# A change to a kernel

A Trainium2 kernel in raw Bass. Each change is traced through the code before it is run; then its result is given, and at the end why.

## The inputs

From the reference program:

~~~python
D_MODEL = 1024
BATCH = 1
SEQ = 256
DEPTH = 2
GRID_W = 64
A_HEADS = 4
A_DH = 64
B_HEADS = 8
B_DH = 64
NA_MAX_ROWS = 8
NA_COLS = 16
T5_BUCKETS = 32
T5_MAX_DIST = 128
Q_BLOCK = 128
C_HEADS = 4
C_DK = 128
C_DV = 256
C_GATE_RANK = 16
C_GATE_NORM = 16.0
C_CHUNK = 64
N_GROUPS = 4
EXP_PER_GROUP = 8
N_EXPERTS = N_GROUPS * EXP_PER_GROUP
TOP_K_IN_GROUP = 2
D_EXPERT = 512
EPS = 1e-6
MIX_WIDTH = A_HEADS * 2 * A_DH + B_HEADS * B_DH
EV_IN = 3 * A_HEADS * 2 * A_DH + 3 * B_HEADS * B_DH
OD_SIZES = (C_HEADS * C_DK, C_HEADS * C_DK, C_HEADS * C_DV, C_HEADS * C_DV, C_GATE_RANK, C_GATE_RANK)
OD_IN = sum(OD_SIZES)
N_EVEN = (DEPTH + 1) // 2
N_ODD = DEPTH // 2
kernel_name = "hybrid_diffattn_natten_gla_hmoe"
_drawn_inputs = setup_inputs
def setup_inputs(seed: int = 0) -> dict:
    key = jax.random.key(seed)
    ks = jax.random.split(key, 26)
    nrm = lambda k, shape, scale: jax.random.normal(k, shape, jnp.float32) * scale
    gain = lambda k, shape: 1.0 + nrm(k, shape, 0.02)
    return {
        'x': nrm(ks[0], (BATCH, SEQ, D_MODEL), 1.0),
        't5_bias': nrm(ks[1], (T5_BUCKETS, A_HEADS), 0.5),
        'norm_mix': gain(ks[2], (DEPTH, D_MODEL)),
        'norm_ffn': gain(ks[3], (DEPTH, D_MODEL)),
        'norm_final': gain(ks[4], (D_MODEL,)),
        'ev_w_in': nrm(ks[5], (N_EVEN, D_MODEL, EV_IN), D_MODEL ** -0.5),
        'ev_lambda': nrm(ks[6], (N_EVEN, 4, A_DH), 0.1),
        'ev_subln': gain(ks[7], (N_EVEN, 2 * A_DH)),
        'ev_rpb': nrm(ks[8], (N_EVEN, B_HEADS, 2 * NA_MAX_ROWS - 1, 2 * NA_COLS - 1), 0.5),
        'ev_w_out': nrm(ks[9], (N_EVEN, MIX_WIDTH, D_MODEL), MIX_WIDTH ** -0.5),
        'od_w_in': nrm(ks[10], (N_ODD, D_MODEL, OD_IN), D_MODEL ** -0.5),
        'od_w_gk_fwd': nrm(ks[11], (N_ODD, C_GATE_RANK, C_HEADS * C_DK), C_GATE_RANK ** -0.5),
        'od_b_gk_fwd': nrm(ks[12], (N_ODD, C_HEADS * C_DK), 0.1),
        'od_w_gk_bwd': nrm(ks[13], (N_ODD, C_GATE_RANK, C_HEADS * C_DK), C_GATE_RANK ** -0.5),
        'od_b_gk_bwd': nrm(ks[14], (N_ODD, C_HEADS * C_DK), 0.1),
        'od_out_norm': gain(ks[15], (N_ODD, C_DV)),
        'od_w_out': nrm(ks[16], (N_ODD, C_HEADS * C_DV, D_MODEL), (C_HEADS * C_DV) ** -0.5),
        'moe_w_grp': nrm(ks[17], (DEPTH, D_MODEL, N_GROUPS), D_MODEL ** -0.5),
        'moe_b_grp': nrm(ks[18], (DEPTH, N_GROUPS), 0.01),
        'moe_w_exp': nrm(ks[19], (DEPTH, D_MODEL, N_EXPERTS), D_MODEL ** -0.5),
        'moe_b_exp': nrm(ks[20], (DEPTH, N_EXPERTS), 0.01),
        'moe_w_gate': nrm(ks[21], (DEPTH, N_EXPERTS, D_MODEL, D_EXPERT), D_MODEL ** -0.5),
        'moe_w_up': nrm(ks[22], (DEPTH, N_EXPERTS, D_MODEL, D_EXPERT), D_MODEL ** -0.5),
        'moe_w_down': nrm(ks[23], (DEPTH, N_EXPERTS, D_EXPERT, D_MODEL), D_EXPERT ** -0.5),
    }
def setup_inputs(seed=0):
    import zlib
    import numpy as np
    out = dict(_drawn_inputs(seed))
    spreads = {}
    factors = {'norm_final': 2.869, 'od_b_gk_fwd': 2.71, 'od_out_norm': 3.193, 'moe_b_exp': 3.342}
    for name, (base, spread) in spreads.items():
        noise = np.random.default_rng([zlib.crc32(name.encode()), seed]).standard_normal(out[name].shape)
        drawn = base * np.exp(spread * noise) if base else spread * noise
        out[name] = __import__('jax').numpy.asarray(drawn.astype(out[name].dtype))
    for name, factor in factors.items():
        out[name] = (out[name] * factor).astype(out[name].dtype)
    return out
~~~

## The kernel

This version passes the check below. Parts that the changes do not touch are left out, as marked.

~~~python
from contextlib import ExitStack
import math
import concourse.bass as bass
import numpy as np
from concourse import mybir
OUTS = ["out"]
P = 128
F32 = mybir.dt.float32
I32 = mybir.dt.int32
ALU = mybir.AluOpType
ACT = mybir.ActivationFunctionType
AX_X = mybir.AxisListType.X
SEQ, D = 256, 1024
# ... lines 14 to 16 left out
HALF = 512
# ... lines 18 to 21 left out
ROWS = SEQ // GRID_W
# ... lines 23 to 25 left out
C_HEADS, C_DK, C_DV, C_RANK, C_CHUNK = 4, 128, 256, 16, 64
# ... lines 27 to 49 left out
UNIT = 8 * HALF
IN_UNITS = 6
LOW = 2 * UNIT
ARENA = 4 * UNIT + LOW
SCRATCH = 1024
PARAMS = 5 * KT + 75
C_IDENT, C_TRIF, C_TRIB, C_RANKU, C_ONES, C_IOTA, C_CMASK, C_FALL, C_END = np.cumsum(
# ... lines 57 to 60 left out
BLOCK_W = 16
# ... lines 62 to 82 left out
    parts = []
# ... lines 84 to 95 left out
    at = P - 1 + np.arange(3 * P)[None, :] - np.arange(P)[:, None]
    return np.ascontiguousarray(np.asarray(t5_bias)[bucket[at]].transpose(0, 2, 1))
def window_bias(rpb):
    keys = column_order().reshape(4, 4 * BLOCK_W)
# ... lines 100 to 103 left out
        for rows, blocks in ((slice(0, EDGE_Q), (2 * t, 2 * t + 1)), (slice(EDGE_Q, P), (2, 1))):
# ... lines 105 to 117 left out
    parts = [blocks(mix[0]), blocks(ffn[0]), blocks(mix[1]), blocks(ffn[1]),
             np.broadcast_to(bias, (P, 72)), np.asarray(a["od_out_norm"]).reshape(2, P).T, np.asarray(a["ev_subln"]).reshape(1, P).T,
             blocks(a["norm_final"])]
    return np.ascontiguousarray(np.concatenate(parts, axis=1))
# ... lines 122 to 131 left out
    for m, at in enumerate((0, 32)):
# ... lines 133 to 142 left out
def build(nc, A, out):
    ctx = ExitStack()
    with ctx:
        def sb(name, shape, dt=F32):
            return ctx.enter_context(nc.sbuf_tensor("sb_" + name, shape, dt))
        def sem(name):
            return ctx.enter_context(nc.semaphore(name))
        ctx.enter_context(nc.allow_non_contiguous_dma(reason="small strided constants"))
        x = sb("x", [P, TILES, D])
        hn = sb("hn", [P, TILES, D])
# ... lines 153 to 156 left out
        weights = sb("weights", [P, IN_UNITS * UNIT + ARENA])
# ... lines 158 to 160 left out
        psum = ctx.enter_context(nc.psum_tensor("psum", [P, 8, HALF], F32))
        unit = [weights[:, u * UNIT:(u + 1) * UNIT] for u in range(IN_UNITS + 3)]
        SLOT = {"gate": 0, "up": 3, "down": 6}
        arena = weights[:, IN_UNITS * UNIT:]
# ... lines 165 to 173 left out
        before = cst[:, C_RANKU:C_RANKU + 128]
# ... lines 175 to 187 left out
        rrms = tiny(10)
# ... lines 189 to 201 left out
        qkT = carve(16 * SEQ).rearrange("p (b t) -> p b t", b=16)
        V0 = carve(TILES * D).rearrange("p (t n) -> p t n", t=TILES)
        biasA = carve(A_HEADS * 3 * P).rearrange("p (h c) -> p h c", h=A_HEADS)
# ... lines 205 to 211 stand in the diff
        pr = carve(2 * HALF).rearrange("p (b n) -> p b n", b=2)
        prT = carve(2 * SEQ).rearrange("p (b n) -> p b n", b=2)
# ... lines 214 to 217 left out
        inv_row = [carve(SEQ)]
# ... lines 219 to 230 left out
        kT = carve(C_HEADS * SEQ).rearrange("p (h t) -> p h t", h=C_HEADS)
# ... lines 232 to 315 left out
        inv_done = sem("inv_done")
# ... lines 317 to 323 left out
        proj_psum = sem("proj_psum")
        block_sums, product_psum = sem("block_sums"), sem("product_psum")
        part_read, block_done = sem("part_read"), sem("block_done")
        proj0_done = sem("proj0_done")
# ... lines 328 to 334 left out
        proj1_done, sg_done = sem("proj1_done"), sem("sg_done")
# ... lines 336 to 377 left out
        GATHER_BANKS = (7, 5, 6, 7)
        PAIR_GATHER_BANKS = (7, 5, 6, 4)
# ... lines 380 to 388 left out
            return 4 * n + n // 2
        def x_blocks(t, r):
# ... lines 391 to 410 stand in the diff
        def sum_column(w, j):
            if w < GATES:
                return weight_sum(w, 1)[:, j]
            if w == GATES:
# ... lines 415 to 421 stand in the diff
            at = (2 * (h % 2) + t) * P
            return psum[:, 6 + h // 2, at:at + P]
        MAIN_COLS = (slice(0, EDGE), slice(GRID_W - EDGE, GRID_W))
# ... lines 425 to 440 left out
        block = ctx.enter_context(nc.Block())
# ... lines 442 to 593 left out
        def _(gp):
            gp.memset(warm, 1.0).then_inc(gp_done, 1)
            gp.memset(dif[:, 0, 0:P], 0.0).then_inc(gp_done, 1)
            def made(ins, count):
                ins.then_inc(block_sums, 1)
                gp.wait_ge(block_sums, count)
            def sum_rows(layer, before):
                gp.wait_ge(hT_done, stages(2 * layer) + 4)
                s1, s2, s3, s4 = (row_sum(layer, i) for i in range(4))
                made(gp.tensor_tensor(s1, token_block(1, 0), token_block(1, 1), ALU.add), before + 1)
                made(gp.tensor_tensor(s2, s1, token_block(0, 0), ALU.subtract), before + 2)
                made(gp.tensor_tensor(s3, token_block(0, 0), token_block(1, 0), ALU.subtract), before + 3)
# ... lines 606 to 620 stand in the diff
                block = weight_block(BY_BLOCKS[w][1], kh, n)
                return block if w == GATES else block.rearrange("p (a b) n -> p a b n", a=2)
            def gate_sum(w):
                t2 = weight_sum(w, 1)
                return t2.rearrange("p (j n) -> p j n", j=4) if w == GATES else t2.rearrange("p a (b n) -> p a b n", b=2)
            def sum_gates(w):
# ... lines 627 to 633 stand in the diff
                b11, b21, b22 = gate_blocks(w, 0, 0), gate_blocks(w, 1, 0), gate_blocks(w, 1, 1)
                gp.wait_ge(product_psum, 6 * w + 1)
                made(gp.tensor_tensor(b11, b22, gate_sum(w), ALU.subtract), SUM_MADE[w]["t1"])
                gp.wait_ge(product_psum, 6 * w + 2)
# ... lines 638 to 644 stand in the diff
                gp.tensor_tensor(wr[:, l], wr[:, l], gain[:, 2 * l + 1].unsqueeze(2).to_broadcast([P, KT, 36]),
                                 ALU.mult).then_inc(wr_scaled, 1)
# ... lines 647 to 667 stand in the diff
        def _(act):
            act.dma_start(lead[:, 0:PARAMS + P], A["lead"]).then_inc(lead_loaded, 16)
# ... lines 670 to 699 left out
            def square_roots(n, t):
                i = TILES * n + t
                act.wait_ge(ms_done, i + 1)
                if n % 2 and t:
                    act.wait_ge(sumsq_done, stages(n) + 5)
                    nc.scalar.activation(rms[:, i:i + 1], sumsq_last[:, n // 2:n // 2 + 1], ACT.Sqrt,
                                         bias=ms_part[:, i:i + 1], scale=1.0 / D).then_inc(rms_done, 1)
                    return
                nc.scalar.activation(rms[:, i:i + 1], rms[:, i:i + 1], ACT.Sqrt).then_inc(rms_done, 1)
            def take_part(w, i):
                layer = BY_BLOCKS[w][0]
                act.wait_ge(product_psum, 6 * w + (1, 3, 4)[i])
                if i == 0:
                    act.wait_ge(inv_done, 2 * layer + 2)
# ... lines 714 to 730 stand in the diff
                    act.wait_ge(sc_done, u + 1)
                    if u >= 2:
# ... lines 733 to 781 left out
            def mixer1():
# ... lines 783 to 785 left out
                for c in range(4):
                    act.wait_ge(labs_done, c + 1)
                    nc.scalar.activation(lgtmp[:, c], lgtmp[:, c], ACT.Exp, scale=-1.0).then_inc(lexp_done, 1)
# ... lines 789 to 804 stand in the diff
                                         ACT.Copy).then_inc(prT_done, 1)
# ... lines 806 to 812 stand in the diff
                                             accum_out=oss1[:, 4 * t + h:4 * t + h + 1]).then_inc(oss_done, 1)
                def roots(i):
# ... lines 815 to 817 left out
                def gate_row(w):
                    act.wait_ge(block_done, blocks_before(w) + 3)
                    g = sg1[:, 0, (w - GATES) * HALF:(w - GATES + 1) * HALF]
                    nc.scalar.activation(g, g, ACT.Silu).then_inc(sg_done, 1)
                def gate_block(w):
                    act.wait_ge(block_done, blocks_before(w) + 2)
                    g = sg1[:, 1, (w - GATES) * HALF + SEQ:(w - GATES + 1) * HALF]
                    nc.scalar.activation(g, g, ACT.Silu).then_inc(sg_done, 1)
                def gate_last(w):
                    act.wait_ge(proj_psum, 2 * IN_UNITS + 2 * BY_BLOCKS[w][1] + 2)
                    i = 2 * TILES + 1
                    at = (w - GATES) * HALF
                    nc.scalar.activation(sg1[:, 1, at:at + SEQ], psum[:, BLOCK_BANKS[w][0], 0:SEQ], ACT.Silu,
# ... lines 831 to 851 stand in the diff
                squares(C_HEADS - 1)
                roots(2)
            def gates_turned(s, group, rows):
                act.wait_ge(s.gselT_psum, group + 1)
                n_t = HALF if rows == ROUND_SLOTS else SEQ
                nc.scalar.activation(gselT.rearrange("p h t -> p (h t)")[0:rows, 0:n_t], psum[0:rows, 7, 0:n_t],
                                     ACT.Copy).then_inc(s.gselT_done, 1)
            def expert_round(s, n, group=None, rows=ROUND_SLOTS, first=False):
# ... lines 860 to 864 left out
                nc.scalar.activation(hidT[:, 0:FT * rows], psum[:, 4, 0:FT * rows], ACT.Copy).then_inc(s.hidT_done, 1)
                act.wait_ge(s.y0_psum, n + 1)
                nc.scalar.activation(ysel[0:rows, 0:HALF], psum[0:rows, 2], ACT.Copy).then_inc(s.y0_done, 1)
# ... lines 868 to 904 left out
        def _(dve):
            def chained(ins, wait=True, count=[0]):
                count[0] += 1
                ins.then_inc(dve_chain, 1)
                if wait:
                    dve.wait_ge(dve_chain, count[0])
            def unchained(ins):
                chained(ins, False)
            def mean_square(n, t):
# ... lines 914 to 916 left out
                part, last = ms_part[:, i:i + 1], sumsq[:, first + 1:first + 2]
# ... lines 918 to 920 left out
                dst = part if n % 2 and t else rms[:, i:i + 1]
# ... lines 922 to 944 left out
            def gains(layer):
                n = 2 * layer
                for k, (t, r) in enumerate(halves_in(n)):
                    dve.wait_ge(hT_psum, stages(n) + k + 1)
                    nc.vector.tensor_tensor(hT[:, 4 * r:4 * r + 4, t * P:(t + 1) * P],
                                            psum[:, 2 * r + t].rearrange("p (j t) -> p j t", j=4),
                                            gain[:, n, 4 * r:4 * r + 4].unsqueeze(2).to_broadcast([P, 4, P]),
# ... lines 952 to 958 stand in the diff
                values = sg1 if w >= GATES else V1 if layer else V0
                at = ((c - (4 if w >= GATES else 2)) * 2 + n) * SEQ
                dst = values[:, t, at:at + SEQ]
                by = rrms[:, TILES * 2 * layer + t:TILES * 2 * layer + t + 1]
                if i < 3:
                    dve.wait_ge(product_psum, 6 * w + (2, 5, 6)[i])
                    dve.wait_ge(part_read, 3 * w + (1, 3, 2)[i])
                    if w == GATES and i == 1:
                        dve.wait_ge(block_sums, SUM_MADE[w]["t4"])
                    nc.vector.scalar_tensor_tensor(out=dst, in0=bank, scalar=by, in1=part(w, (0, 2, 1)[i]),
                                                   op0=ALU.mult, op1=ALU.add).then_inc(block_done, 1)
                else:
                    dve.wait_ge(proj_psum, 2 * IN_UNITS * layer + 2 * c + 2)
                    nc.vector.tensor_scalar(dst, bank, by, None, ALU.mult).then_inc(block_done, 1)
# ... lines 973 to 975 left out
            def mixer0():
                def projected(i):
                    dve.wait_ge(proj_psum, i + 1)
                    c, half = i // 2, i % 2
                    bank = psum[:, i % 2]
                    if c == 5:
                        nc.vector.tensor_scalar(V0[:, half, HALF:D], bank, rrmsB[:, half:half + 1], None, ALU.mult
                                                ).then_inc(proj0_done, 1)
                    elif c == 4:
                        raw = bank.rearrange("p (k r i h w) -> p k h r i w", k=2, r=ROWS, i=2, h=2)
                        inv = inv_row[0].rearrange("p (r i h w) -> p h r i w", r=ROWS, i=2, h=2)
                        for k in range(2):
                            dst = qkT[:, 12 + 2 * half + k, :].rearrange("p (h i r w) -> p h r i w", h=2, i=2, r=ROWS)
                            for h in range(2):
                                ins = nc.vector.tensor_tensor(dst[:, h], raw[:, k, h], inv[:, h], ALU.mult)
                        ins.then_inc(proj0_done, 1)
                    elif c == 3:
                        raw = bank.rearrange("p (b r w) -> p b r w", b=2, r=ROWS)
                        inv = inv_row_q.rearrange("p (r w) -> p r w", r=ROWS)
                        for at, cols in QUERY_PARTS:
                            n = ROWS * (cols.stop - cols.start)
                            dst = qkT[:, 8 + 2 * half:10 + 2 * half, at:at + n].rearrange("p b (r w) -> p b r w", r=ROWS)
                            by = inv[:, :, cols].unsqueeze(1).to_broadcast([P, 2, ROWS, cols.stop - cols.start])
                            ins = nc.vector.tensor_tensor(dst, raw[:, :, :, cols], by, ALU.mult)
                        ins.then_inc(proj0_done, 1)
                    else:
                        b = {0: 0, 1: 4}[c] + 2 * half
                        nc.vector.scalar_tensor_tensor(
                            out=qkT[:, b:b + 2, :], in0=bank.rearrange("p (b t) -> p b t", b=2),
                            scalar=A_DH ** -0.5 if c == 0 else 1.0,
                            in1=inv_row[0].unsqueeze(1).to_broadcast([P, 2, SEQ]), op0=ALU.mult, op1=ALU.mult
# ... lines 1007 to 1016 stand in the diff
                chained(nc.vector.tensor_reduce(rrmsB, spread, AX_X, ALU.add))
# ... lines 1018 to 1020 left out
                nc.vector.tensor_reduce(lamc[:, 0:2], prod, AX_X, ALU.add).then_inc(lam_sum, 1)
# ... lines 1022 to 1064 left out
                def placed_B(v):
                    dve.wait_ge(o_psum, 8 + v + 1)
                    o = psum[:, PAIR_BANKS[v], 0:SEQ].rearrange("p (t q) -> p t q", t=TILES)
                    dst = mixT[:, 4 + v].rearrange("p (r w) -> p r w", r=ROWS)
# ... lines 1069 to 1097 left out
                scale = oms[:, 8:16].rearrange("p (t h) -> p h t", t=TILES)
# ... lines 1099 to 1147 left out
            def mixer1():
# ... lines 1149 to 1157 left out
                def projected(i):
                    dve.wait_ge(proj_psum, 2 * IN_UNITS + i + 1)
                    bank = psum[:, i % 2]
                    dst = (qT, kT)[i // 2][:, 2 * (i % 2):2 * (i % 2) + 2, :]
                    nc.vector.scalar_tensor_tensor(
                        out=dst, in0=bank.rearrange("p (h t) -> p h t", h=2), scalar=C_DK ** -0.5 if i < 2 else 1.0,
                        in1=inv_row[1].unsqueeze(1).to_broadcast([P, 2, SEQ]), op0=ALU.mult, op1=ALU.mult
                        ).then_inc(proj1_done, 1)
# ... lines 1166 to 1169 left out
                projected(1)
                for c in range(4):
# ... lines 1172 to 1198 stand in the diff
                    mask = cmask.unsqueeze(1).to_broadcast([P, 2, 2, P])
                    a4 = att.rearrange("p (t m i) -> p t m i", t=2, m=2)
# ... lines 1201 to 1206 left out
                    nc.vector.tensor_tensor(attm[:, h % 3].rearrange("p (t i) -> p t i", t=2), a4[:, :, 0],
                                            a4[:, :, 1], ALU.add).then_inc(att_done, 1)
                def states(h, step):
                    dve.wait_ge(u_psum, 3 * h + step + 1)
                    for m in range(2):
# ... lines 1212 to 1214 left out
                        dst = state[:, h % 2, m, step]
# ... lines 1216 to 1221 left out
                    if step:
                        for m in range(2):
                            c = step if m == 0 else 3 - step
                            dst = state[:, h % 2, m, step]
# ... lines 1226 to 1235 left out
                def mean_squares(i):
                    dve.wait_ge(oss_done, 8 + 2 * OUT_HEADS[i].stop)
                    nc.vector.tensor_scalar(head_values(orr1, i), head_values(oss1, i), 1.0 / C_DV, EPS,
                                            ALU.mult, ALU.add).then_inc(oms_done, 1)
# ... lines 1240 to 1247 left out
                def turned(r):
                    dve.wait_ge(mixT_psum, 2 + r + 1)
                    nc.vector.tensor_tensor(mixT[:, 2 * r:2 * r + 2, :],
                                            psum[:, r].rearrange("p (v t) -> p v t", v=2),
# ... lines 1252 to 1278 stand in the diff
                divided(0)
                gated(C_HEADS - 2)
# ... lines 1281 to 1586 left out
        def _(pe):
            def mm(o, l, r, start, stop):
                return nc.tensor.matmul(o, l, r, start=start, stop=stop, skip_group_check=True)
# ... lines 1590 to 1648 left out
            def project(layer, c, i, group, step, by_token, free=None):
# ... lines 1650 to 1666 left out
                if step == 1:
                    ins.then_inc(proj_psum, 1)
            def block_product(w, i):
                layer, c = BY_BLOCKS[w]
# ... lines 1671 to 1692 stand in the diff
                    product(second, token_block(0, 1), block(1, 0), True).then_inc(product_psum, 1)
# ... lines 1694 to 1706 stand in the diff
                    product(first, row_sum(layer, 2), block(0, 1), False).then_inc(product_psum, 1)
                elif i == 5:
                    pe.wait_ge(part_read, 3 * w + 3)
                    product(second, row_sum(layer, 3), block(1, 1), False).then_inc(product_psum, 1)
                else:
                    pe.wait_ge(block_done, before + 2)
                    pe.wait_ge(block_sums, made["t4"])
                    product(first, token_block(1, 1), block(1, 0), False).then_inc(proj_psum, 2)
            def project_by_blocks(w):
                for i in range(7):
                    block_product(w, i)
# ... lines 1718 to 1745 left out
                    ins.then_inc(out_psum, 1)
            def mixer0():
# ... lines 1748 to 1764 stand in the diff
                    for m in range(2):
                        rows = slice(64 * m, 64 * m + 64)
                        ins = mm(psum[:, 2 + m, 0:SEQ], qkT[rows, b, t * P:(t + 1) * P], qkT[rows, b + 4, :],
                                 True, True)
# ... lines 1769 to 1775 stand in the diff
                    for t in range(TILES):
                        for m in range(2):
                            rows = slice(64 * m, 64 * m + 64)
# ... lines 1779 to 1794 left out
                def values(u):
                    pe.wait_ge(prT_done, u + 1)
                    h, t = u // 2, u % 2
                    for k in range(2):
                        ins = mm(head_A(h, t), prT[:, u % 2, k * P:(k + 1) * P],
                                 V0[:, k, h * P:(h + 1) * P], k == 0, k == 1)
                    ins.then_inc(o_psum, 1)
# ... lines 1802 to 1808 stand in the diff
                        for m in range(2):
                            col = HALF + (2 * v + m) * B_DH
# ... lines 1811 to 1819 left out
                def turn_mix():
                    for r in range(2):
                        pe.wait_ge(mix_done, r + 1)
                        for i in range(4):
# ... lines 1824 to 1835 stand in the diff
                    project0(6 + u // 2, u % 2)
                    if u < 8:
# ... lines 1838 to 1852 left out
            def mixer1():
                def project1(g, step):
                    c = g // 2
                    if g < 2:
                        free = None
                    else:
                        free = (proj1_done, g - 1)
                    project(1, c, g % 2, g, step, None, free)
# ... lines 1861 to 1864 left out
                def scores(h):
# ... lines 1866 to 1869 left out
                    for t in range(TILES):
                        for m in range(2):
                            ts = slice(t * P, (t + 1) * P)
# ... lines 1873 to 1913 left out
                project1(0, 0)
                project1(0, 1)
# ... lines 1916 to 1924 stand in the diff
                        for t in range(TILES):
# ... lines 1926 to 1964 stand in the diff
                pe.wait_ge(sg_done, 2 * 3)
                def turn_o1(r):
# ... lines 1967 to 2013 left out
            def gather_pair(s, gn, after, b, k):
                if b == 0:
                    pe.wait_ge(s.early_sel, 2 * k + 2 if s is main else k + 1)
                bank = PAIR_GATHER_BANKS[b]
# ... lines 2018 to 2027 left out
            def gather_round(s, gn, after, h):
                pe.wait_ge(s.sel_done, gn * 2 + 1)
                for b in range(2):
                    bank = GATHER_BANKS[2 * h + b]
# ... lines 2032 to 2273 left out
~~~

## The check

Each version is built for the chip and then run in the instruction-level simulator with its race detector on. The run must end, and the outputs must be finite and agree with the reference within bounds. A version can fail by a data race, a semaphore race, a deadlock, NaN or inf, wrong values, a read of memory that it has not written, or a refusal by the build. The simulator fills memory that was never written with NaN and refuses most reads of bytes that still belong to an earlier tile.

## Change 1, to the kernel above

~~~diff
--- before.py
+++ after.py
@@ -205,7 +205,7 @@
         B_PAIRS = B_HEADS // 2
         biasB = carve(B_HEADS * TILES * P).rearrange("p (v n) -> p v n", v=B_PAIRS)
         at = used[0]
-        block_scratch = [arena[:, at:at + 2 * D]]
+        block_scratch = [arena[:, at:at + 2 * D], arena[:, 4 * UNIT:4 * UNIT + 2 * D], hn.rearrange("p t n -> p (t n)")]
         row_sums = [arena[:, at + 2 * D:at + 4 * D]]
         parts = [arena[:, at + 4 * D:at + 4 * D + 3 * SEQ]]
         sc = carve(2 * HALF).rearrange("p (b n) -> p b n", b=2)
@@ -391,20 +391,26 @@
             if (t, r) == (1, 0):
                 return hid.rearrange("p (j t) -> p j t", j=4)
             return hT[:, 4 * r:4 * r + 4, t * P:(t + 1) * P]
-        BY_BLOCKS = ((0, 2), (1, 2), (1, 3), (1, 4), (1, 5))
-        GATES = 3
-        BLOCK_BANKS = ((2, 0), (0, 1), (1, 0), (0, 1), (1, 0))
-        SUM_MADE = (dict(t2=6, t3=7, t4=8), dict(t2=14, t3=15, t4=23), dict(t2=17, t3=18, t4=24),
-                    dict(t3=19, t2=20, t1=25, t4=26), dict(t3=21, t2=22, t1=27, t4=28))
+        BY_BLOCKS = ((0, 1), (0, 2), (1, 1), (1, 2), (1, 3), (1, 4), (1, 5))
+        TURNED = (0, 2)
+        GATES = 5
+        BLOCK_BANKS = ((3, 1), (2, 0), (0, 1), (1, 0), (0, 1), (1, 0), (0, 1))
+        SUM_MADE = (dict(t2=6, t3=7, t4=11), dict(t2=9, t3=10, t4=12),
+                    dict(t2=18, t3=19, t4=23), dict(t2=21, t3=22, t4=30), dict(t2=25, t3=26, t4=31),
+                    dict(t3=27, t2=28, t1=32, t4=33), dict(t3=34, t2=35, t1=36, t4=37))
         def blocks_before(w):
             return 4 * min(w, GATES) + 3 * max(w - GATES, 0)
         def token_block(t, kh):
             return hT[:, 4 * kh:4 * kh + 4, t * P:(t + 1) * P]
         def weight_block(c, kh, n):
             return unit[c].rearrange("p (j n) -> p j n", j=KT)[:, 4 * kh:4 * kh + 4, n * SEQ:(n + 1) * SEQ]
+        def turned_block(c, kh, n):
+            return unit[c].rearrange("p (b k m) -> p b k m", b=4, k=2)[:, 2 * n:2 * n + 2, kh]
         def row_sum(layer, i):
             return row_sums[layer][:, i * HALF:(i + 1) * HALF].rearrange("p (j t) -> p j t", j=4)
         def weight_sum(w, i):
+            if w in TURNED:
+                return block_scratch[w][:, i * D:(i + 1) * D].rearrange("p (b m) -> p b m", b=2)
             if w < GATES:
                 return block_scratch[w][:, i * D:(i + 1) * D].rearrange("p (j n) -> p j n", j=4)
             return (sg1[:, 1, :], hn[:, :, SEQ:3 * SEQ])[w - GATES]
@@ -415,7 +421,7 @@
                 return sg1[:, 1, j * SEQ:(j + 1) * SEQ]
             return hn[:, j // 2, (1 + j % 2) * SEQ:(2 + j % 2) * SEQ]
         def part(w, i):
-            return parts[(0, 1, 1, 2, 2)[w]][:, i * SEQ:(i + 1) * SEQ]
+            return parts[(0, 0, 1, 1, 1, 2, 2)[w]][:, i * SEQ:(i + 1) * SEQ]
         PROJ_UNITS = 12
         PAIR_BANKS = (2, 3, 0, 1)
         def head_A(h, t):
@@ -606,15 +612,18 @@
                 made(gp.tensor_tensor(s4, token_block(0, 1), s2, ALU.subtract), before + 4)
             def sum_weights(w):
                 layer, c = BY_BLOCKS[w]
-                b11, b12, b21, b22 = (weight_block(c, kh, n) for kh in range(2) for n in range(2))
+                block = turned_block if w in TURNED else weight_block
+                b11, b12, b21, b22 = (block(c, kh, n) for kh in range(2) for n in range(2))
                 t1, t2 = (weight_sum(w, i) for i in range(2))
                 gp.wait_ge(in_full[c], 16 * (layer + 1))
+                if w == 2:
+                    gp.wait_ge(inv_done, 4)
                 made(gp.tensor_tensor(t1, b12, b11, ALU.subtract), SUM_MADE[w]["t2"] - 1)
                 made(gp.tensor_tensor(t2, b22, t1, ALU.subtract), SUM_MADE[w]["t2"])
                 made(gp.tensor_tensor(b12, b22, b12, ALU.subtract), SUM_MADE[w]["t3"])
             def sum_last(w):
                 c = BY_BLOCKS[w][1]
-                b21, t2 = weight_block(c, 1, 0), weight_sum(w, 1)
+                b21, t2 = (turned_block if w in TURNED else weight_block)(c, 1, 0), weight_sum(w, 1)
                 gp.wait_ge(product_psum, 6 * w + 2)
                 made(gp.tensor_tensor(b21, b21, t2, ALU.subtract), SUM_MADE[w]["t4"])
             def gate_blocks(w, kh, n):
@@ -627,7 +636,7 @@
                 b11, b12, b22 = gate_blocks(w, 0, 0), gate_blocks(w, 0, 1), gate_blocks(w, 1, 1)
                 gp.wait_ge(in_full[BY_BLOCKS[w][1]], 16 * 2)
                 if w > GATES:
-                    gp.wait_ge(inv_done, 4)
+                    gp.wait_ge(product_psum, 6 * 2 + 4)
                 made(gp.tensor_tensor(b12, b22, b12, ALU.subtract), SUM_MADE[w]["t3"])
                 made(gp.tensor_tensor(gate_sum(w), b12, b11, ALU.add), SUM_MADE[w]["t2"])
             def sum_gates_last(w):
@@ -638,7 +647,9 @@
                 made(gp.tensor_tensor(b21, b21, gate_sum(w), ALU.subtract), SUM_MADE[w]["t4"])
             sum_rows(0, 0)
             sum_weights(0)
+            sum_weights(1)
             sum_last(0)
+            sum_last(1)
             gp.wait_ge(lead_loaded, 16)
             gp.wait_ge(cst_loaded, 2 * 16)
             for l in range(2):
@@ -647,21 +658,23 @@
             gp.wait_ge(wr_scaled, 2)
             for t in range(TILES):
                 rows = slice(64 * (1 - t), 64 * (2 - t))
-                gp.wait_ge(proj0_done, 9 + t)
+                gp.wait_ge(proj0_done, 7 + t)
                 if t:
                     gp.wait_ge(mid_done, t)
                 gp.tensor_copy(Vmid[rows], V0[rows, t, HALF:D]).then_inc(mid_done, 1)
             for layer in range(2):
                 if layer:
-                    sum_rows(1, 8)
-                    for w in (1, 2):
-                        sum_weights(w)
-                    for w in (3, 4):
-                        sum_gates(w)
-                    for w in (1, 2):
-                        sum_last(w)
-                    for w in (3, 4):
-                        sum_gates_last(w)
+                    sum_rows(1, 12)
+                    sum_weights(2)
+                    sum_weights(3)
+                    sum_last(2)
+                    sum_weights(4)
+                    sum_gates(5)
+                    sum_last(3)
+                    sum_last(4)
+                    sum_gates_last(5)
+                    sum_gates(6)
+                    sum_gates_last(6)
                 gp.wait_ge(up_quarter_used, 3 * layer + 2)
                 gp.memset(moe_sum[:, :, :], 0.0).then_inc(sum_cleared, 1)
         @block.scalar
@@ -714,17 +727,20 @@
                     if w:
                         act.wait_ge(block_done, blocks_before(w))
                 n = TILES * 2 * layer + (0, 0, 1)[i]
-                bank = BLOCK_BANKS[w][(0, 0, 1)[i]]
-                nc.scalar.activation(part(w, i), psum[:, bank, 0:SEQ], ACT.Copy, scale=rrms[:, n:n + 1]
-                                     ).then_inc(part_read, 1)
+                bank = psum[:, BLOCK_BANKS[w][(0, 0, 1)[i]], 0:SEQ]
+                if w in TURNED:
+                    nc.scalar.activation(part(w, i), bank, ACT.Copy).then_inc(part_read, 1)
+                else:
+                    nc.scalar.activation(part(w, i), bank, ACT.Copy, scale=rrms[:, n:n + 1]).then_inc(part_read, 1)
             def mixer0():
                 act.wait_ge(hT_done, 4)
                 for j in range(KT):
                     nc.scalar.activation(hTc[:, j].rearrange("p (c r w) -> p c r w", r=ROWS, w=BLOCK_W),
                                          hT[:, j].rearrange("p (r c w) -> p c r w", r=ROWS, w=BLOCK_W),
                                          ACT.Copy).then_inc(hTc_done, 1)
-                for i in range(3):
-                    take_part(0, i)
+                for w in range(2):
+                    for i in range(3):
+                        take_part(w, i)
                 act.wait_ge(lam_sum, 1)
                 nc.scalar.activation(lamc[:, 0:2], lamc[:, 0:2], ACT.Exp).then_inc(lam_exp, 1)
                 def probs(u):
@@ -789,16 +805,18 @@
                 for c in range(4):
                     act.wait_ge(lexp_done, c + 1)
                     nc.scalar.activation(lgtmp[:, c], lgtmp[:, c], ACT.Ln, bias=1.0).then_inc(lln_done, 1)
+                for i in range(3):
+                    take_part(2, i)
                 for h in range(C_HEADS):
                     act.wait_ge(cum_psum, h + 1)
                     b = psum[:, 4 + h].rearrange("p (m t) -> p m t", m=2)
                     nc.scalar.activation(ep[:, h], b, ACT.Exp).then_inc(exp_done, 1)
                     nc.scalar.activation(en[:, h], b, ACT.Exp, scale=-1.0).then_inc(exp_done, 1)
                     if h >= C_HEADS - 2:
-                        take_part(1, h - (C_HEADS - 2))
-                take_part(1, 2)
+                        take_part(3, h - (C_HEADS - 2))
+                take_part(3, 2)
                 for i in range(3):
-                    take_part(2, i)
+                    take_part(4, i)
                 def keys(h):
                     act.wait_ge(prT_psum, 12 + h + 1)
                     nc.scalar.activation(ktok[:, h % 2].rearrange("p t m n -> p (t m n)"), psum[:, 3],
@@ -806,7 +824,7 @@
                 def squares(h):
                     act.wait_ge(o1_psum, h + 1)
                     if h == 1:
-                        act.wait_ge(block_sums, SUM_MADE[4]["t4"])
+                        act.wait_ge(block_sums, SUM_MADE[6]["t4"])
                     for t in range(TILES):
                         nc.scalar.activation(o1[:, t, h * C_DV:(h + 1) * C_DV],
                                              psum[:, 6 + h % 2, t * C_DV:(t + 1) * C_DV], ACT.Square,
@@ -831,21 +849,21 @@
                                          scale=rrms[:, i:i + 1]).then_inc(sg_done, 1)
                 keys(0)
                 for i in range(3):
-                    take_part(3, i)
+                    take_part(5, i)
                 keys(1)
-                gate_block(3)
-                gate_row(3)
-                gate_last(3)
+                gate_block(5)
+                gate_row(5)
+                gate_last(5)
                 keys(2)
-                take_part(4, 0)
+                take_part(6, 0)
                 squares(0)
-                take_part(4, 1)
-                take_part(4, 2)
+                take_part(6, 1)
+                take_part(6, 2)
                 keys(3)
                 squares(1)
-                gate_block(4)
-                gate_row(4)
-                gate_last(4)
+                gate_block(6)
+                gate_row(6)
+                gate_last(6)
                 roots(0)
                 squares(C_HEADS - 2)
                 roots(1)
@@ -952,7 +970,26 @@
                                             ALU.mult).then_inc(hT_done, 1)
                 for t in range(TILES):
                     inverse(n, t)
+            def turned_piece(w, i):
+                layer = BY_BLOCKS[w][0]
+                t, n = ((0, 0), (1, 1), (0, 1), (1, 0))[i]
+                bank = psum[:, BLOCK_BANKS[w][(1, 0, 1, 0)[i]], 0:SEQ].rearrange("p (b t) -> p b t", b=2)
+                ts = slice(t * P, (t + 1) * P)
+                dst = kT[:, 2 * n:2 * n + 2, ts] if layer else qkT[:, 4 + 2 * n:6 + 2 * n, ts]
+                by = inv_row[layer][:, ts].unsqueeze(1).to_broadcast([P, 2, P])
+                if i < 3:
+                    dve.wait_ge(product_psum, 6 * w + (2, 5, 6)[i])
+                    dve.wait_ge(part_read, 3 * w + (1, 3, 2)[i])
+                    other = part(w, (0, 2, 1)[i]).rearrange("p (b t) -> p b t", b=2)
+                    chained(nc.vector.tensor_tensor(dst, bank, other, ALU.add))
+                    nc.vector.tensor_tensor(dst, dst, by, ALU.mult).then_inc(block_done, 1)
+                else:
+                    dve.wait_ge(proj_psum, 2 * IN_UNITS * layer + 2 * BY_BLOCKS[w][1] + 2)
+                    nc.vector.tensor_tensor(dst, bank, by, ALU.mult).then_inc(block_done, 1)
             def take_block(w, i):
+                if w in TURNED:
+                    turned_piece(w, i)
+                    return
                 layer, c = BY_BLOCKS[w]
                 t, n = ((0, 0), (1, 1), (0, 1), (1, 0))[i]
                 bank = psum[:, BLOCK_BANKS[w][(1, 0, 1, 0)[i]], 0:SEQ]
@@ -1007,10 +1044,11 @@
                             ).then_inc(proj0_done, 1)
                 take_inv_row(0)
                 chained(nc.vector.tensor_scalar(inv_row_q, inv_row[0], B_DH ** -0.5, None, ALU.mult))
-                for i in range(4):
+                for i in range(2):
                     projected(i)
-                for i in range(4):
-                    take_block(0, i)
+                for w in range(2):
+                    for i in range(4):
+                        take_block(w, i)
                 dve.wait_ge(tables_loaded, 3 * 16)
                 chained(nc.vector.tensor_tensor(spread, spread, inv_row[0].unsqueeze(1).to_broadcast([P, TILES, SEQ]),
                                                 ALU.mult))
@@ -1172,27 +1210,28 @@
                     dve.wait_ge(lmin_done, c + 1)
                     dve.wait_ge(lln_done, c + 1)
                     nc.vector.tensor_tensor(lg[:, c], lg[:, c], lgtmp[:, c], ALU.subtract).then_inc(lg_done, 1)
-                projected(2)
-                projected(3)
-                take_block(1, 0)
+                for i in range(4):
+                    take_block(2, i)
+                take_block(3, 0)
                 dve.wait_ge(exp_done, 2 * C_HEADS)
                 for m, last in ((0, C_CHUNK - 1), (1, 0)):
                     src = ep[:, :, m, :].rearrange("p h (c i) -> p h c i", i=C_CHUNK)[:, :, :, last]
                     dst = lastg[:, m]
                     chained(nc.vector.tensor_copy(dst, src))
-                dve.wait_ge(proj1_done, 4)
+                dve.wait_ge(proj1_done, 2)
+                dve.wait_ge(block_done, blocks_before(3))
                 def decayed(h):
                     for src, e in ((qT, ep), (kT, en)):
                         nc.vector.tensor_tensor(e[:, h], e[:, h], src[:, h:h + 1, :].to_broadcast([P, 2, SEQ]),
                                                 ALU.mult).then_inc(qe_done, 1)
                 decayed(0)
                 for i in range(1, 4):
-                    take_block(1, i)
-                take_block(2, 0)
+                    take_block(3, i)
+                take_block(4, 0)
                 decayed(1)
                 decayed(2)
                 for i in range(1, 4):
-                    take_block(2, i)
+                    take_block(4, i)
                 decayed(3)
                 def masked(h):
                     dve.wait_ge(sc_psum, 12 + h + 1)
@@ -1252,27 +1291,27 @@
                                             outn.unsqueeze(2).to_broadcast([P, 2, SEQ]), ALU.mult
                                             ).then_inc(mixT_done, 1)
                 masked(0)
-                take_block(3, 0)
+                take_block(5, 0)
                 states(0, 0)
                 states(0, 1)
                 masked(1)
-                take_block(3, 1)
-                take_block(3, 2)
+                take_block(5, 1)
+                take_block(5, 2)
                 states(0, 2)
                 states(1, 0)
                 masked(2)
                 states(1, 1)
-                take_block(4, 0)
+                take_block(6, 0)
                 states(1, 2)
                 gated(0)
                 states(2, 0)
                 states(2, 1)
                 masked(3)
                 states(2, 2)
-                take_block(4, 1)
+                take_block(6, 1)
                 gated(1)
                 states(3, 0)
-                take_block(4, 2)
+                take_block(6, 2)
                 states(3, 1)
                 states(3, 2)
                 mean_squares(0)
@@ -1671,22 +1710,36 @@
                 first, second = BLOCK_BANKS[w]
                 made, before = SUM_MADE[w], blocks_before(w)
                 def product(bank, rows, weights, start):
+                    if w in TURNED:
+                        for nb in range(2):
+                            for j in range(4):
+                                ins = mm(psum[:, bank, nb * P:(nb + 1) * P], weights[:, nb, j * P:(j + 1) * P], rows[:, j],
+                                         start and j == 0, j == 3)
+                        return ins
                     for j in range(4):
                         ins = mm(psum[:, bank, 0:SEQ], rows[:, j], weights(j), start and j == 0, j == 3)
                     return ins
                 def block(kh, n):
-                    return lambda j: weight_block(c, kh, n)[:, j]
+                    return turned_block(c, kh, n) if w in TURNED else lambda j: weight_block(c, kh, n)[:, j]
+                def summed(k):
+                    if w in TURNED:
+                        return weight_sum(w, k)
+                    return (lambda j: sum_column(w, j)) if k else lambda j: weight_sum(w, 0)[:, j]
                 if i == 0:
                     pe.wait_ge(in_full[c], 16 * (layer + 1))
-                    if w == 1:
-                        pe.wait_ge(proj1_done, 3)
-                    elif w:
-                        pe.wait_ge(block_done, before - (1 if w <= GATES else 0))
+                    if w == 2:
+                        pe.wait_ge(proj1_done, 1)
+                    elif w == 6:
+                        pe.wait_ge(block_done, before)
+                    elif w > 2:
+                        pe.wait_ge(block_done, before - 1)
                     product(first, token_block(0, 0), block(0, 0), True).then_inc(product_psum, 1)
                 elif i == 1:
                     if w < 2:
-                        pe.wait_ge(*((proj0_done, 3), (proj1_done, 4))[layer])
-                    elif w <= GATES:
+                        pe.wait_ge(proj0_done, 2 - w)
+                    elif w == 2:
+                        pe.wait_ge(proj1_done, 2)
+                    elif w < 6:
                         pe.wait_ge(block_done, before)
                     else:
                         pe.wait_ge(sg_done, 3)
@@ -1694,13 +1747,12 @@
                 elif i == 2:
                     pe.wait_ge(part_read, 3 * w + 1)
                     pe.wait_ge(block_sums, made["t2"])
-                    product(first, row_sum(layer, 1), lambda j: sum_column(w, j), False).then_inc(product_psum, 1)
+                    product(first, row_sum(layer, 1), summed(1), False).then_inc(product_psum, 1)
                 elif i == 3:
                     pe.wait_ge(block_done, before + 1)
                     if w >= GATES:
                         pe.wait_ge(block_sums, made["t1"])
-                    weights = block(0, 0) if w >= GATES else lambda j: weight_sum(w, 0)[:, j]
-                    product(second, row_sum(layer, 0), weights, True).then_inc(product_psum, 1)
+                    product(second, row_sum(layer, 0), block(0, 0) if w >= GATES else summed(0), True).then_inc(product_psum, 1)
                 elif i == 4:
                     pe.wait_ge(part_read, 3 * w + 2)
                     pe.wait_ge(block_sums, made["t3"])
@@ -1748,17 +1800,17 @@
                 def project0(g, step):
                     c = g // 2
                     free = None
-                    if 2 <= g < 4:
-                        free = (proj0_done, g - 1)
-                    elif g == 6:
-                        free = (block_done, 3)
-                    elif g > 6:
-                        free = (proj0_done, g - 3)
+                    if g == 6:
+                        free = (block_done, 7)
+                    elif g == 7:
+                        free = (block_done, 4)
+                    elif g > 7:
+                        free = (proj0_done, g - 5)
                     project(0, c, g % 2, g, step, column_tokens if c == 5 else None, free)
                 def scores(u):
                     if u == 0:
-                        pe.wait_ge(proj0_done, 4)
-                        pe.wait_ge(block_done, 4)
+                        pe.wait_ge(proj0_done, 2)
+                        pe.wait_ge(block_done, 8)
                     if u >= 1:
                         pe.wait_ge(sc_read, u)
                     b, t = u // 2, u % 2
@@ -1769,7 +1821,7 @@
                     ins.then_inc(sc_psum, 1)
                 def scores_B(v):
                     if v == 0:
-                        pe.wait_ge(proj0_done, 8)
+                        pe.wait_ge(proj0_done, 6)
                     pe.wait_ge(sc_read, 8 + v)
                     q = qkT[:, 8 + v, :]
                     k = qkT[:, 12 + v, :].rearrange("p (c n) -> p c n", c=4)
@@ -1802,7 +1854,7 @@
                 def values_B(v):
                     pe.wait_ge(prT_done, 8 + v + 1)
                     if v == 0:
-                        pe.wait_ge(proj0_done, 10)
+                        pe.wait_ge(proj0_done, 8)
                         pe.wait_ge(sc_read, 12)
                     p = prTB[:, v].rearrange("p (m t q) -> p m t q", m=2, t=TILES)
                     for t in range(TILES):
@@ -1824,12 +1876,13 @@
                             b, t = 2 * r + i // 2, i % 2
                             ins = nc.tensor.transpose(psum[:, 2 + r, i * P:(i + 1) * P], mix[:, t, b * P:(b + 1) * P], ident)
                         ins.then_inc(mixT_psum, 1)
-                for g in range(4):
+                for g in range(2):
                     project0(g, 0)
                     if g == 0:
                         spread_inverse(0)
                     project0(g, 1)
                 project_by_blocks(0)
+                project_by_blocks(1)
                 for u in range(PROJ_UNITS):
                     if u == 11:
                         scores_B(3)
@@ -1916,9 +1969,9 @@
                 pe.wait_ge(gT_done, 2)
                 for c in range(4):
                     gates(c)
-                for g in range(1, 4):
-                    project1(g, 0)
-                    project1(g, 1)
+                project1(1, 0)
+                project1(1, 1)
+                project_by_blocks(2)
                 pe.wait_ge(lg_done, 4)
                 for h in range(C_HEADS):
                     for m in range(2):
@@ -1926,39 +1979,39 @@
                             ins = mm(psum[:, 4 + h, m * SEQ + t * P:m * SEQ + (t + 1) * P],
                                      lg[:, 2 * t + m, h * P:(h + 1) * P], tri[m], True, True)
                     ins.then_inc(cum_psum, 1)
-                for w in (1, 2):
+                for w in (3, 4):
                     project_by_blocks(w)
                 scores(0)
-                block_product(3, 0)
-                block_product(3, 1)
+                block_product(5, 0)
+                block_product(5, 1)
                 chunk_kv(0, 0)
-                block_product(3, 2)
-                block_product(3, 3)
+                block_product(5, 2)
+                block_product(5, 3)
                 chunk_kv(0, 1)
                 scores(1)
-                block_product(3, 4)
-                block_product(3, 5)
+                block_product(5, 4)
+                block_product(5, 5)
                 chunk_kv(0, 2)
-                block_product(3, 6)
+                block_product(5, 6)
                 chunk_kv(1, 0)
                 scores(2)
                 chunk_kv(1, 1)
-                block_product(4, 0)
-                block_product(4, 1)
+                block_product(6, 0)
+                block_product(6, 1)
                 chunk_kv(1, 2)
                 outputs(0)
                 chunk_kv(2, 0)
-                block_product(4, 2)
-                block_product(4, 3)
+                block_product(6, 2)
+                block_product(6, 3)
                 chunk_kv(2, 1)
                 scores(3)
-                block_product(4, 4)
+                block_product(6, 4)
                 chunk_kv(2, 2)
                 outputs(1)
                 chunk_kv(3, 0)
-                block_product(4, 5)
+                block_product(6, 5)
                 chunk_kv(3, 1)
-                block_product(4, 6)
+                block_product(6, 6)
                 chunk_kv(3, 2)
                 outputs(2)
                 outputs(3)
~~~

### Trace

**Step 1: inventory, in diff order.**
- `block_scratch`: now three literal entries: the old region, `arena[4*UNIT:+2*D]`, and `hn`.
- `BY_BLOCKS` gains (0,1) and (1,1), `TURNED=(0,2)`, `GATES=5`. `BLOCK_BANKS` and `SUM_MADE` are renumbered. New `turned_block`, and a `weight_sum` branch.
- `part`: index map for seven products.
- GpSimd: `sum_weights` handles turned blocks, with an `inv_done` wait for w=2. `sum_gates` waits on `product_psum` 16. The schedules of both layers are reordered. The `proj0_done` wait is 7+t.
- ScalarE: unscaled `take_part` for turned blocks, and calls renumbered.
- VectorE: new `turned_piece` into `qkT` or `kT`, fewer `projected` calls, and `decayed` waits on `proj1_done` 2 and `block_done` 12.
- TensorE: turned `product` in two halves, `summed`, new bank waits, new `project0` frees, and calls renumbered.

**Step 2: scratch indexing.** `block_scratch[w]` is read for w up to 4, and three entries are printed. The old text had one literal entry yet used w=1 and 2, so the left-out lines must extend the list. With three literal entries the extension lands at 3 and 4. Whether `arena[4*UNIT:...]` is free in layer 0 depends on left-out carve lines, so nothing is claimed there.

**Step 3: layer 0 counts on `block_sums`.** `made` increments by one and then waits for its stated count. `sum_rows(0, 0)` gives 1 to 4. `sum_weights(0)` gives 5, 6, 7 (t2=6, t3=7). `sum_weights(1)` gives 8, 9, 10 (t2=9, t3=10). `sum_last(0)` is 11 and `sum_last(1)` is 12. Every count agrees with the table. `sum_last(1)` waits for `product_psum` 8, which comes from block 1's second product; TensorE gets there once block 0 has used its t4=11, already made by then. Nothing circular.

**Step 4: layer 0 banks.** Groups g=0 and g=1 fill banks 0 and 1. Block 0 uses (3,1), and its second product waits `proj0_done` 2-0=2, so bank 1 is drained. Block 1 uses (2,0) and waits `proj0_done` 1, so bank 0 is drained. Then g=6 writes bank 0. Its last reader is piece 2 of block 1, the 7th `block_done`, and the wait is `(block_done, 7)`. g=7 writes bank 1, last read by block 0, and waits 4. g=8 waits `proj0_done` 3, which is g=6's evacuation (0 and 1 give 2, g=6 gives 3). g=10 and g=11 give 7 and 8, matching `7 + t` and the `values_B` wait of 8. `scores` uses banks 2 and 3 after `block_done` 8. Bank order closes. Where `spread_inverse` writes is left out.

**Step 5: shared parts in layer 0.** `parts[0]` serves w=0 and w=1. `take_part(1, 0)` waits `block_done` `blocks_before(1)`=4, after all readers of block 0's parts. The `part_read` thresholds 3w+1 to 3w+3 follow the call order. In `turned_piece` the sum goes through `chained`, whose wait precedes the in-place multiply, so the same-engine read after write is covered.

**Step 6: written bits in the turned product.** Does a product in two column halves keep accumulating correctly? For i=0, `start and j == 0` is true for nb=0 and again for nb=1, in the same bank and on all quadrants. The Trainium skill's PSUM page says that a `first_mm` matmul clears the bits of the whole 2 KiB bank in the quadrants it writes, leaving the data. So after nb=1's start, columns 0 to 127 hold the first product with clear bits. Product i=2 has start False: at nb=0, j=0 it overwrites those columns instead of adding. The first product is lost from half of the sum that `take_part` and later pieces use. The old code had one 256-column group, so it had one start. Half of these outputs in `qkT` and `kT` would be finite but wrong. This is a value fault, visible only if the run ends.

**Step 7: layer 1 counts on `block_sums`.** GpSimd stands at 12.
- `sum_rows(1, 12)`: 13, 14, 15, 16.
- `sum_weights(2)`: 17, 18, 19, against t2=18, t3=19.
- `sum_weights(3)`: 20, 21, 22, against t2=21, t3=22.
- `sum_last(2)`: 23, against t4=23.
- `sum_weights(4)`: 24, 25, 26, against t2=25, t3=26.
- `sum_gates(5)`: 27 then 28, against t3=27, t2=28.
- `sum_last(3)`: this is the 29th increment, but `SUM_MADE[3]` says `t4=30`.

So `gp.wait_ge(block_sums, count)` asks for 30 when the semaphore is at 29.

**Step 8: can anything supply the missing increment?** The next increments, from `sum_last(4)`, stand behind this wait on the same queue. For the old table the same count runs 9 to 12, 13 to 15, 16 to 18, 19, 20, 21, 22, 23, 24, 25, 26, 27, 28. It matches with no gap, so no other increment existed in the left-out lines, and the diff adds none outside `made`. `sum_gates` has exactly two `made` calls, printed whole. The value 29 is simply skipped, and no schedule can reach 30.

**Step 9: spread of the stall.** TensorE's `block_product(3, 6)` waits `made["t4"]`=30 and stops too. Piece 3 of block 3 on VectorE waits for that block's `proj_psum`, ScalarE's later `take_part(4, 0)` waits for `product_psum`, and GpSimd never reaches `up_quarter_used`. Is GpSimd certain to arrive there? `sum_last(2)` needs `product_psum` 14 (second product of block 2), released by `proj1_done` 2. `sum_last(3)` needs `product_psum` 20, released by `block_done` 12. Both are reachable.

**Step 10: remaining places.** Block 2 uses banks (0,1) after `proj1_done` 1 and 2, and block 3 bank 1 after `block_done` 11, the piece 2 reader. `hn` as scratch is written after `inv_done` 4. `sum_gates(6)` would rewrite part of it after `product_psum` 16, the product that reads t1; t2's reader in product 15 precedes it. Blocks 5 and 6 keep disjoint banks behind 19, 20 and 23. No race shows in printed lines.

**Step 11: weighing.** Two faults stand. The overwritten half of the turned accumulation gives wrong values, but these would be compared only at the end. The missing count 29 stops GpSimd in layer 1 on every schedule, before any output comparison. The forecast is a hang, with a race over the unseen `arena[4*UNIT:]` region as the lesser possibility.

Verdict before the run: it deadlocks (chance of passing: 2 in 100).

### Result

The version deadlocked.

~~~text
DeadlockException: Deadlock detected!
simulate(): machine quiescent with 22 timeline(s) still parked — deadlock:
  Core 0: PL waits for an instruction of its own.
  The program has branches, so an instruction said to be still to come may never run.
  Core 0: PL is stuck at I-2601 (EventSemaphore, just before kernel.py:628): block_sums (Sem153) is 29 and must be >= 30. PL I-2602 (TensorTensor, kernel.py:628) would add 1, but comes 1 instruction after this wait, on the same engine; 6 more instructions would add to it.
  Core 0: PE is stuck at I-8833 (Matmult, kernel.py:1628): block_sums (Sem153) is 29 and must be >= 30. PL I-2602 (TensorTensor, kernel.py:628) would add 1, but comes 1 instruction after I-2601, where PL is stuck; 6 more instructions would add to it.
  Core 0: DVE is stuck at I-4599 (TensorScalarPtr, kernel.py:1009): proj_psum (Sem152) is 16 and must be >= 18. PE I-8836 (Matmult, kernel.py:1628) would add 2, but comes 3 instructions after I-8833, where PE is stuck; 3 more instructions would add to it.
  Core 0: SP is st
~~~

## Trying a fix

Steps 7 and 8 found it: `block_sums` is 29, while GpSimd, and TensorE behind it, need `t4=30`; I-2602 is `sum_last(4)`. The later entries need recounting to 29 through 36. Step 6's second start, hidden so far, is mended too. The message is cut at SP.

~~~diff
--- before.py
+++ after.py
@@ -397,6 +397,6 @@
         BLOCK_BANKS = ((3, 1), (2, 0), (0, 1), (1, 0), (0, 1), (1, 0), (0, 1))
         SUM_MADE = (dict(t2=6, t3=7, t4=11), dict(t2=9, t3=10, t4=12),
-                    dict(t2=18, t3=19, t4=23), dict(t2=21, t3=22, t4=30), dict(t2=25, t3=26, t4=31),
-                    dict(t3=27, t2=28, t1=32, t4=33), dict(t3=34, t2=35, t1=36, t4=37))
+                    dict(t2=18, t3=19, t4=23), dict(t2=21, t3=22, t4=29), dict(t2=25, t3=26, t4=30),
+                    dict(t3=27, t2=28, t1=31, t4=32), dict(t3=33, t2=34, t1=35, t4=36))
         def blocks_before(w):
             return 4 * min(w, GATES) + 3 * max(w - GATES, 0)
@@ -1715,5 +1715,5 @@
                             for j in range(4):
                                 ins = mm(psum[:, bank, nb * P:(nb + 1) * P], weights[:, nb, j * P:(j + 1) * P], rows[:, j],
-                                         start and j == 0, j == 3)
+                                         start and nb == 0 and j == 0, j == 3)
                         return ins
                     for j in range(4):
~~~

Every `made` count now equals its increment, ending at 36, which `squares(1)` also reads. One start per bank clears the bits for both halves; the second half then overwrites, and later products add to both. The risk is a fault behind the old stall: a race on `hn` in layer 1, or wrong values from the unseen weight layout or scratch. The printed waits cover `hn`, so passing is likelier. Chance of passing: 77 in 100.

The patched version passed the check.

The pass confirms that the renumbered table lets the simulated run end and that race and value checks hold; the patched version was not run on a chip. The patch cures the fault: each count names its real increment. No wait or overlap is given up, and the change's order stays. The start hunk was not run alone, so its effect is unproven by itself.

## Why change 1 failed

The rule comes from the code: `made` adds one to `block_sums` and then waits for the absolute count it was given, so each count handed to `made` must be the number of increments issued up to and including its own: a higher one can never be reached there, and a lower one would let a wait pass before that increment. Before the change the table matched its calls without a gap. A chip would hang too: nothing behind the wait on that queue can raise the semaphore, and the Trainium skill's hang page lists unsatisfiable semaphore waits as a cause.

The trace in hindsight. The forecast of a hang was right; steps 7 and 8 decided it, and their recount holds. Step 10 is false where it says "Blocks 5 and 6 keep disjoint banks behind 19, 20 and 23": `BLOCK_BANKS` gives (1, 0) and (0, 1), the same two banks, and block 6's bank 1 is guarded by `sg_done` 3. Step 6's second fault follows from the Trainium skill's PSUM page; the failing run never compared outputs, and the patched version removes the second start. Its sentence "Half of these outputs in `qkT` and `kT` would be finite but wrong" reaches too far: piece 0 adds only the first two products, whose data the second start leaves in place, so one column half of each of pieces 1 to 3 would be wrong. Step 2 and the end of step 4 rested on left-out lines. The patched version keeps the `arena[4*UNIT:...]` entry and passed, so the check found no fault in that region.

To carry over. When a change reorders or adds steps that wait on absolute counts of one semaphore, list every increment in issue order beside the table and look for a skipped value. When a PSUM accumulation is split into column halves of the same bank and later products still add to both halves, check that the second half's `start` does not clear the first half's written bits.
